# A change to a kernel

A Trainium2 kernel in Tile. Each change is traced through the code before it is run; then its result is given, and at the end why.

## The inputs

From the reference program:

~~~python
D_MODEL = 1024
BATCH = 1
SEQ = 256
DEPTH = 1
D_POOL = D_MODEL // 2
POOL_WINDOWS = (2, 4, 8, 16)
N_POOL_GROUPS = len(POOL_WINDOWS)
POOL_GROUP_DIM = D_POOL // N_POOL_GROUPS
V_HEAD_DIM = 64
N_HEADS = (D_MODEL // 2) // V_HEAD_DIM
D_ATTN = N_HEADS * V_HEAD_DIM
D_MIX = D_POOL + D_ATTN
QK_NOPE_DIM = 64
QK_ROPE_DIM = 32
QK_DIM = QK_NOPE_DIM + QK_ROPE_DIM
Q_LORA_RANK = D_MODEL // 4
KV_LORA_RANK = D_MODEL // 8
ROPE_THETA = 10000.0
Q_BLOCK = 128
D_IN_PROJ = D_POOL + Q_LORA_RANK + KV_LORA_RANK + QK_ROPE_DIM
N_EXPERTS = 32
TOP_K = 4
D_EXPERT = D_MODEL
SWIGLU_ALPHA = 1.702
SWIGLU_LIMIT = 7.0
MOE_BLOCK = 128
RMS_EPS = 1e-6
HEAD_DIM = 64
N_HEADS_2 = D_MODEL // HEAD_DIM
ML_HEADS = N_HEADS_2 // 4
FOX_HEADS = (N_HEADS_2 - ML_HEADS) // 2
MOBA_HEADS = N_HEADS_2 - ML_HEADS - FOX_HEADS
FOX_W = FOX_HEADS * HEAD_DIM
ML_W = ML_HEADS * HEAD_DIM
MOBA_W = MOBA_HEADS * HEAD_DIM
ML_CHUNK = 64
ML_CONV = 4
MOBA_BLOCK = 256
MOBA_TOPK = 3
ALIBI_MAX = 8.0
def setup_inputs(seed=0):
    out = dict(first_inputs(seed))
    for name, value in second_inputs(seed + 1).items():
        if name != "x":
            out[name + "_2"] = value
    return out
def setup_inputs(seed=0):
    import zlib
    import numpy as np
    out = dict(_drawn_inputs(seed))
    spreads = {}
    factors = {'b_gate_up': 8.0,
     'b_down': 8.0,
     'b_ada_2': 5.238,
     'norm1_g_2': 8.0,
     'norm2_g_2': 8.0,
     'fox_f_bias_2': 8.0,
     'fox_q_g_2': 8.0,
     'fox_k_g_2': 8.0,
     'ml_conv_b_2': 64.0,
     'ml_i_bias_2': 64.0,
     'ml_f_bias_2': 8.0,
     'ml_h_g_2': 53.041,
     'moba_q_g_2': 8.0,
     'moba_k_g_2': 8.0}
    for name, (base, spread) in spreads.items():
        noise = np.random.default_rng([zlib.crc32(name.encode()), seed]).standard_normal(out[name].shape)
        drawn = base * np.exp(spread * noise) if base else spread * noise
        out[name] = __import__('jax').numpy.asarray(drawn.astype(out[name].dtype))
    for name, factor in factors.items():
        out[name] = (out[name] * factor).astype(out[name].dtype)
    return out
~~~

## The kernel

This version passes the check below. Parts that the changes do not touch are left out, as marked.

~~~python
import math
from contextlib import contextmanager
import numpy as np
import concourse.bass as bass
import concourse.tile as tile
from concourse import mybir
from concourse._compat import with_exitstack
F32 = mybir.dt.float32
F32R = mybir.dt.float32r
BF = mybir.dt.bfloat16
I32 = mybir.dt.int32
U32 = mybir.dt.uint32
AF = mybir.ActivationFunctionType
OP = mybir.AluOpType
AX = mybir.AxisListType
PSUM = bass.MemoryType.PSUM
P = 128
T = 256
NT = 2
D = 1024
KD = 8
E = 32
# ... lines 23 to 27 left out
EPS = 1e-6
# ... lines 29 to 55 left out
RS = -1.0 / 8192
# ... lines 57 to 70 left out
NADA = 5
D1, D2 = 5, 6
class Net:
    def __init__(self, ctx, tc, a, out, dbg=None):
        self.tc, self.nc, self.a, self.out = tc, tc.nc, a, out
        self.dbg = dbg or {}
        self.const = ctx.enter_context(tc.tile_pool(name="const", bufs=1))
        self.ringp = ctx.enter_context(tc.tile_pool(name="ring", bufs=RING))
        self.depth = RING
        self.ps = ctx.enter_context(tc.tile_pool(name="ps", bufs=4, space=PSUM))
        self.loads, self.tiles = [], {}
        self.issued = self.released = 0
        self.uid = 0
    def dump(self, name, ap):
        if name in self.dbg:
            self.nc.sync.dma_start(self.dbg[name], ap)
# ... lines 87 to 98 left out
    def nm(self, s):
        self.uid += 1
        return f"{s}_{self.uid}"
    def tl(self, pool, shape, tag, bufs=1, dt=F32):
        return pool.tile(shape, dt, name=self.nm(tag), tag=tag, bufs=bufs)
    def acc(self):
        return self.ps.tile([P, 512], F32, name=self.nm("acc"), tag="acc", bufs=4)
    def tr(self):
        return self.ps.tile([P, 512], F32, name=self.nm("tr"), tag="tr", bufs=4)
    def plan(self, key, src, shape):
        self.loads.append((key, src, shape))
    def pump(self):
        while True:
# ... lines 112 to 115 left out
            key, src, shape = self.loads[self.issued]
# ... lines 117 to 165 left out
    def mm(self, out, l, r, start, stop):
        self.nc.tensor.matmul(out, lhsT=l, rhs=r, start=start, stop=stop, skip_group_check=True)
# ... lines 168 to 200 left out
        nc.scalar.activation(r, v, AF.Ln, bias=self.eps, scale=1.0)
        nc.scalar.activation(r, r, AF.Exp, bias=0.0, scale=-0.5)
        nc.vector.tensor_scalar(v, v, EPS, None, op0=OP.add)
# ... lines 204 to 210 left out
    def rsqrt(self, pool, v, n, tag, scale=1.0, eps=True):
        nc = self.nc
        y = self.tl(pool, [P, n], "rs" + tag, 2)
        t = self.tl(pool, [P, n], "rt" + tag, 2)
        if eps:
            nc.vector.tensor_scalar(v, v, scale, EPS, op0=OP.mult, op1=OP.add)
        nc.vector.tensor_scalar(t.bitcast(I32), v.bitcast(I32), 1, None, op0=OP.arith_shift_right)
        nc.vector.tensor_scalar(y.bitcast(I32), t.bitcast(I32), -1.0, 1597463007.0, op0=OP.mult, op1=OP.add)
        for i in range(3):
            if n == 1:
                nc.vector.scalar_tensor_tensor(t, y, v, y, op0=OP.mult, op1=OP.mult)
            else:
                nc.vector.tensor_tensor(t, y, y, op=OP.mult)
                nc.vector.tensor_tensor(t, t, v, op=OP.mult)
            nc.vector.scalar_tensor_tensor(y, t, (3.0, 12.0, 768.0)[i], y, op0=OP.subtract, op1=OP.mult)
        return y
    def meansq(self, dst, src, n, scratch):
        self.nc.scalar.activation(scratch, src, AF.Square, bias=0.0, scale=1.0 / math.sqrt(n), accum_out=dst)
    def rows_T(self, src, nk, k0, tt, hi, lo):
        nc = self.nc
        for g in range(0, nk, 4):
# ... lines 232 to 235 left out
            dh, dl = (d[:, k0 + g:k0 + g + 4, tt * P:(tt + 1) * P] for d in (hi, lo))
# ... lines 237 to 293 left out
    def constants(self):
        nc, a, c = self.nc, self.a, self.const
        self.eps = c.tile([P, 1], F32, name="eps")
# ... lines 297 to 300 left out
        for tt in range(NT):
# ... lines 302 to 308 left out
        self.ident = c.tile([P, P], F32, name="ident")
        nc.gpsimd.memset(self.ident, 1.0)
        nc.gpsimd.affine_select(self.ident, self.ident, pattern=[[1, P]], compare_op=OP.is_equal, fill=0.0, base=0,
                                channel_multiplier=-1)
# ... lines 313 to 384 left out
    def attention(self, pool, n, scores, bias_of, val, scale, finish, bank, between=None):
# ... lines 386 to 419 left out
    def head(self):
        nc, c = self.nc, self.const
        tl = self.tl
        with self.tc.tile_pool(name="hp", bufs=1, reuse_waits="tile") as hp:
            scr = tl(hp, [P, D], "scr", 1, BF)
# ... lines 425 to 428 left out
            ET = mybir.EngineType
# ... lines 430 to 545 left out
            def fill():
# ... lines 547 to 549 left out
                for n in range(2):
                    ps = [self.acc(), self.acc()]
# ... lines 552 to 589 left out
        nc, tl, a = self.nc, self.tl, self.a
# ... lines 591 to 593 left out
        self.bp = bp = tl(hp, [P, 512], "bp")
# ... lines 595 to 609 left out
        g_.tensor_tensor(bp, bp, psb, op=OP.mult)
    def pool_in(self, hp, H, rx, gain):
        nc, tl = self.nc, self.tl
# ... lines 613 to 621 left out
        for tt in range(NT):
# ... lines 623 to 625 left out
        nc, tl, mg = self.nc, self.tl, self.mg
# ... lines 627 to 640 left out
        for tt in range(NT):
            for g in range(4):
                self.mm(yp[tt][:, g * P:(g + 1) * P], dT[:, g, tt * P:(tt + 1) * P], wp[:, g, :], g == 0, g == 3)
        for tt in range(NT):
# ... lines 645 to 649 left out
    def ada_setup(self):
        nc, c = self.nc, self.const
        self.cs = c.tile([P, KD], F32, name="cs")
        v = self.vcol("c_2", 0, KD)
        nc.scalar.activation(self.cs, v, AF.Exp, bias=0.0, scale=-1.0)
        nc.vector.tensor_scalar(self.cs, self.cs, 1.0, None, op0=OP.add)
        nc.vector.reciprocal(self.cs, self.cs)
        nc.vector.tensor_tensor(self.cs, self.cs, v, op=OP.mult)
        self.mod = c.tile([P, 48], F32, name="mod")
        self.adan, self.aacc = 0, None
        self.mr = c.tile([P, 512], F32, name="mr")
    def ada_step(self, n):
        nc = self.nc
        for i in range(self.adan, self.adan + n):
            o, m, k, nk = ADA[i]
            first, last = i in GRPS, i + 1 in GRPS
            w = self.chunk(("ada", i)).rearrange("p a (b c) -> p (a b) c", c=512)
            if MODE[i] == "d":
                for j in range(4):
                    c = self.cs[:, k + j * nk // 4:k + j * nk // 4 + 1]
                    if first:
                        ins = nc.vector.tensor_scalar(w[:, j], w[:, j], c, None, op0=OP.mult)
                    else:
                        ins = nc.vector.scalar_tensor_tensor(w[:, j], w[:, j], c, self.aacc[1][:, j], op0=OP.mult, op1=OP.add)
                    self.tc.keep_in_program_order(ins)
                if not first:
                    self.release(self.aacc[0])
                self.aacc = ("ada", i), w
                if not last:
                    continue
            pieces = []
            if MODE[i] == "p":
                pieces.append((("ada", i), w, [self.cs[:, k + j * nk // 4:k + j * nk // 4 + 1] for j in range(4)]))
            if self.aacc and (last or MODE[i] == "p"):
                pieces.append((*self.aacc, [self.ones[:, 0:1]] * 4))
                self.aacc = None
            if first or MODE[i - 1] == "d":
                self.adap = self.tr()
                self.adas = True
            for x, (key, w, cs) in enumerate(pieces):
                for j in range(4):
                    ins = nc.tensor.matmul(self.adap[32 * j:32 * j + 32, :], lhsT=cs[j].to_broadcast([P, 32]), rhs=w[:, j],
                                           start=self.adas, stop=last and x == len(pieces) - 1, skip_group_check=True,
                                           tile_position=(0, 32 * j))
                    if j == 0:
                        self.tc.keep_in_program_order(ins)
                self.adas = False
                self.release(key)
            if last:
                nc.scalar.copy(self.mr, self.adap)
        self.adan += n
# ... lines 701 to 712 left out
    def late_constants(self):
        nc, c = self.nc, self.const
        self.ada_finish(0, 2048)
        self.gF = c.tile([P, D], F32, name="gF")
        nc.gpsimd.dma_start(self.gF, self.a["g_final"].rearrange("(o n) -> o n", o=1).to_broadcast([P, D]))
        self.A1 = c.tile([P, KD], F32, name="A1")
# ... lines 719 to 724 left out
    def rowbc(self, dst, colsl, scale=1.0):
# ... lines 726 to 733 left out
        tl = self.tl
# ... lines 735 to 739 left out
    def route_setup(self, hp):
        c, tl = self.const, self.tl
# ... lines 742 to 745 left out
        self.G, self.rk, self.sel = (c.tile([P, NT, E], F32, name=n) for n in ("G", "rk", "sel"))
# ... lines 747 to 761 left out
    def route_split(self, tt, n):
# ... lines 763 to 766 left out
        lo = nc.vector.tensor_tensor(self.hl[:, tt, sl], x, self.hh[:, tt, sl], op=OP.subtract)
# ... lines 768 to 770 left out
    def route(self, hp):
        nc, tl = self.nc, self.tl
        sel = self.sel
        lg, v8, i8, if8 = self.rt
        for tt in range(NT):
# ... lines 776 to 786 left out
            nc.vector.tensor_tensor(eq, self.iota_e[:, :, None].to_broadcast([P, E, 4]),
                                    if8[:, tt, None, 0:4].to_broadcast([P, E, 4]), op=OP.is_equal)
            nc.vector.tensor_reduce(out=sel[:, tt, :], in_=eq, axis=AX.X, op=OP.add)
        self.route_split(0, 1)
        p = self.tr()
        self.mm(p[:, 0:E], self.stri, sel[:, 0, :], True, True)
        self.mm(p[:, E:2 * E], self.ones, sel[:, 0, :], True, False)
        self.mm(p[:, E:2 * E], self.stri, sel[:, 1, :], False, True)
        nc.vector.scalar_tensor_tensor(self.rk, p[:, :2 * E].rearrange("p (a b) -> p a b", a=2), 1.0, sel, op0=OP.add,
                                       op1=OP.mult)
        self.dump("rk", self.rk)
    def gate_values(self, mp):
        nc, sel = self.nc, self.sel
# ... lines 800 to 803 left out
        keep = self.tc.keep_in_program_order
        keep(nc.vector.tensor_scalar(nv, v8[:, :, 0], -1.0, None, op0=OP.mult))
        for tt in range(NT):
            keep(nc.scalar.activation(ex[:, tt, :], lg[:, tt, :], AF.Exp, bias=nv[:, tt:tt + 1], scale=1.0))
        for tt in range(NT):
            keep(nc.vector.scalar_tensor_tensor(ex[:, tt, :], ex[:, tt, :], 1.0, sel[:, tt, :], op0=OP.mult, op1=OP.mult,
                                                accum_out=gs[:, tt:tt + 1]))
        nc.vector.reciprocal(gs, gs)
        for tt in range(NT):
            nc.vector.tensor_scalar(self.G[:, tt, :], ex[:, tt, :], gs[:, tt:tt + 1], None, op0=OP.mult)
        self.dump("G", self.G)
    def counts(self, mp):
        nc = self.nc
        p = self.tr()
        for tt in range(NT):
            self.mm(p[:, 0:E], self.ones, self.sel[:, tt, :], tt == 0, tt == 1)
# ... lines 820 to 827 left out
    def moe_biases(self):
        nc, g = self.nc, self.nc.gpsimd
        self.bb = self.const.tile([96, 2048], BF, name="bb")
        self.selb = self.const.tile([96, E], BF, name="selb")
# ... lines 832 to 835 left out
        bf = self.chunk(("bias",))
        o = self.bb
        keep = self.tc.keep_in_program_order
        keep(nc.scalar.copy(o, bf))
        for n in (64, 32):
            keep(nc.vector.tensor_tensor(bf[:n], bf[:n], o[:n], op=OP.subtract))
            keep(nc.scalar.copy(o[:n], bf[:n]))
    def moe(self):
        nc, c, tl = self.nc, self.const, self.tl
        with self.tc.tile_pool(name="mp", bufs=1, reuse_waits="tile") as mp, \
                self.tc.tile_pool(name="ep", bufs=1, side="right", reuse_waits="tile") as self.ep:
# ... lines 847 to 849 left out
            def gather(g):
                e0 = g * GRP
                Pm = tl(mp, [P, NT, GRP, CAP], "Pm", 1, F32R)
                for tt in range(NT):
                    nc.vector.tensor_tensor(Pm[:, tt], self.rk[:, tt, e0:e0 + GRP][:, :, None].to_broadcast([P, GRP, CAP]),
                                            self.iota_c[:, None, :].to_broadcast([P, GRP, CAP]), op=OP.is_equal)
# ... lines 856 to 860 left out
                def scale():
                    p = self.tr()
                    for tt in range(NT):
                        self.mm(p[:, :256], self.rf[:, tt:tt + 1].to_broadcast([P, P]), Ps[tt].bitcast(F32), tt == 0, tt == 1)
                    nc.scalar.copy(rg, p[:, :256])
                def part(p, k, i):
                    src = (self.hh, self.hl)[i]
                    for j in range(2):
                        for tt in range(NT):
                            self.mm(p[:, j * 256:(j + 1) * 256], src[:, tt, (k + j) * P:(k + j + 1) * P], Ps[tt],
# ... lines 871 to 875 left out
                if g == 0:
                    ps = [self.tr(), self.tr(), self.acc(), self.acc()]
                    for k in range(0, KD, 2):
                        part(ps[k // 2], k, 0)
                    scale()
                    for k in range(0, KD, 2):
                        part(ps[k // 2], k, 1)
                        evac(ps[k // 2], k)
                    self.gate_values(mp)
                else:
                    scale()
# ... lines 887 to 893 left out
                for tt in range(NT):
                    for s in range(2):
                        nc.vector.tensor_tensor(Pg[:, tt, :, s], Pm[:, tt],
                                                self.G[:, tt, e0:e0 + GRP][:, :, None].to_broadcast([P, GRP, CAP]),
                                                op=OP.mult)
                PG[g] = Pg
            def scat_T(g):
                Pg = PG.pop(g)
                s_ = tl(mp, [P, GRP, T], "ST", 2)
                for e in range(0, GRP, 2):
                    p = self.tr()
                    for j in range(2):
                        for tt in range(NT):
                            nc.tensor.transpose(p[:, j * T + tt * P:j * T + (tt + 1) * P],
                                                Pg[:, tt, e + j].rearrange("p a b -> p (a b)"), self.ident)
                    nc.vector.tensor_copy(s_[:, e:e + 2, :], p.rearrange("p (a b) -> p a b", a=2))
                ST[g] = s_
            def gate_up(e):
                g, i = divmod(e, GRP)
                pg, pu = self.acc(), self.acc()
# ... lines 914 to 921 left out
                for d, o in ((pg, 0), (pu, 1024)):
                    for s in range(2):
                        nc.tensor.matmul(d[64 * s:64 * s + 64, :], lhsT=self.selb[:, e:e + 1].to_broadcast([96, CAP]),
# ... lines 925 to 927 left out
            def down(e):
                act = pend[e]
                p = self.tr()
                for j in range(4):
                    nc.tensor.transpose(p[:, j * P:(j + 1) * P], act[:, j * P:(j + 1) * P], self.ident)
                aT = tl(mp, [P, 4, P], "aT", 1)
                nc.scalar.activation(aT.rearrange("p a b -> p (a b)"), p, AF.Copy, scale=0.5)
# ... lines 935 to 947 left out
                i = nc.scalar.copy(ys, pd)
                if e == E - 1:
                    self.tc.keep_in_program_order(i)
                pend[e] = ys
            def scatter(e, then=None):
                g, i = divmod(e, GRP)
                ys = pend.pop(e)
                for tt in range(NT):
                    for s in range(2):
# ... lines 957 to 960 left out
                        if then:
                            self.tc.keep_in_program_order(ins)
                            then(tt, s)
            def b_down():
                GT = tl(mp, [E, T], "Pm")
                p = self.tr()
                for tt in range(NT):
                    nc.tensor.transpose(p[:E, tt * P:(tt + 1) * P], self.G[:, tt, :], self.ident)
                nc.vector.tensor_copy(GT, p[:E, :T])
                for tt in range(NT):
                    for n in range(2):
# ... lines 972 to 974 left out
                        self.tc.keep_in_program_order(i)
                        d = self.x[:, tt, n * 512:(n + 1) * 512]
                        nc.vector.tensor_tensor(d, p, d, op=OP.add)
            bd = tl(mp, [E, D], "bd")
# ... lines 979 to 981 left out
            self.release(("bias",))
            for e in range(E):
# ... lines 984 to 992 left out
                    self.late_constants()
                if e % GRP == GRP - 2 and e // GRP + 1 < E // GRP:
                    gather(e // GRP + 1)
                    scat_T(e // GRP + 1)
                if e == 2:
                    b_down()
                if e == 19:
                    scatter(e)
# ... lines 1001 to 1010 stand in the diff
                self.meansq(s[:, 2 + h:3 + h], y[:, tt, sl], D, scr[:, sl])
            scatter(E - 1, sums)
            self.dump("x2", self.x)
    def swiglu(self, mp, pg, pu):
        nc = self.nc
        gc = mp.tile([P, 512], F32, name=self.nm("gc"), tag="gc", bufs=1)
        sg = mp.tile([P, 512], F32, name=self.nm("sg"), tag="sg", bufs=1)
        uc = mp.tile([P, 512], F32, name=self.nm("uc"), tag="uc", bufs=1)
        nc.vector.tensor_scalar(gc, pg, 7.0, None, op0=OP.min)
        nc.scalar.activation(sg, gc, AF.Tanh, scale=0.851)
# ... lines 1021 to 1024 left out
    def overflow(self, mp):
# ... lines 1026 to 1029 left out
        def piece(src):
            w = mp.tile([P, 512], F32, name=self.nm("ow"), tag="bd", bufs=1)
            nc.sync.dma_start(w, src)
            return w
        def expert(e):
            for tt in range(NT):
                aT = mp.tile([P, KD, P], F32, name=self.nm("oT"), tag="Pg", bufs=1)
                for n in range(2):
                    ps = [self.acc(), self.acc()]
                    for k in range(KD):
                        l = self.hT2[:, k, tt * P:(tt + 1) * P]
                        for i in range(2):
                            c = i * 1024 + n * 512
                            w = piece(wg[bass.ds(e, 1), k * P:(k + 1) * P, c:c + 512].rearrange("o p n -> p (o n)"))
                            self.mm(ps[i], l, w, k == 0, k == KD - 1)
                    gu = []
                    for i in range(2):
                        c = i * 1024 + n * 512
                        b = mp.tile([P, 512], F32, name=self.nm("ob"), tag=("aT", "ys")[i], bufs=1)
                        nc.sync.dma_start(b, bg[bass.ds(e, 1), c:c + 512].to_broadcast([P, 512]))
                        nc.vector.tensor_tensor(b, ps[i], b, op=OP.add)
                        gu.append(b)
                    act = self.swiglu(mp, gu[0], gu[1])
                    p = self.tr()
                    for j in range(4):
                        nc.tensor.transpose(p[:, j * P:(j + 1) * P], act[:, j * P:(j + 1) * P], self.ident)
                    nc.scalar.activation(aT[:, 4 * n:4 * n + 4, :].rearrange("p a b -> p (a b)"), p, AF.Copy, scale=0.5)
# ... lines 1057 to 1064 left out
        with tc.If(m > CAP):
            hT = self.tl(mp, [P, KD, T], "xg", 2)
            for tt in range(NT):
                h = self.tl(mp, [P, D], "Pg", 1)
                nc.vector.tensor_tensor(h, self.hh[:, tt, :], self.hl[:, tt, :], op=OP.add)
                nc.vector.tensor_scalar(h, h, self.rf[:, tt:tt + 1], None, op0=OP.mult)
                for g in range(0, KD, 4):
                    p = self.tr()
                    for j in range(4):
                        nc.tensor.transpose(p[:, j * P:(j + 1) * P], h[:, (g + j) * P:(g + j + 1) * P], self.ident)
                    nc.vector.tensor_tensor(hT[:, g:g + 4, tt * P:(tt + 1) * P], p.rearrange("p (a b) -> p a b", a=4),
                                            self.vcol("g_ffn_norm", g, 4)[:, :, None].to_broadcast([P, 4, P]), op=OP.mult)
            self.hT2 = hT
            with tc.For_i(0, E, 1) as e:
# ... lines 1079 to 1126 stand in the diff
            Xh = self.big([P, KD, T], F32R, "c")
            Xl = self.big([P, KD, T], F32R, "c")
# ... lines 1129 to 1147 stand in the diff
        def tl(shape, tag, bufs=1, dt=F32):
            return self.tl(bp, shape, tag, bufs, dt)
        def proj(name, n, p):
            for h in range(2):
                w = self.chunk((name, h))
                for q in range(2):
                    s = self.pre.pop(0) if self.pre else self.split(w[:, 2 * q:2 * q + 2, :], PIN)
                    for kk in range(2):
                        k = 4 * h + 2 * q + kk
                        for tt in range(NT):
                            l = (Xh[:, k, tt * P:(tt + 1) * P], Xl[:, k, tt * P:(tt + 1) * P])
# ... lines 1159 to 1162 left out
        def xs(name, n):
            p = [self.acc(), self.acc()]
# ... lines 1165 to 1170 left out
        def heads_T(p, out, gain):
            ms = tl([P, 2 * FOX], "ms", 2)
            sq = tl([P, NT, 384], "sq")
            for tt in range(NT):
                nc.scalar.activation(sq[:, tt, :], p[tt][:, :384], AF.Square, bias=0.0)
            nc.vector.tensor_reduce(out=ms, in_=sq.rearrange("p t (h d) -> p (t h) d", d=64), axis=AX.X, op=OP.add)
            r = self.rsqrt(bp, ms, 2 * FOX, "h", 1.0 / 64)
            for tt in range(NT):
                nc.vector.tensor_tensor(sq[:, tt, :].rearrange("p (h d) -> p h d", d=64),
                                        p[tt][:, :384].rearrange("p (h d) -> p h d", d=64),
                                        r[:, tt * FOX:(tt + 1) * FOX, None].to_broadcast([P, FOX, 64]), op=OP.mult)
                q = self.tr()
                for j in range(3):
                    nc.tensor.transpose(q[:, j * P:(j + 1) * P], sq[:, tt, j * P:(j + 1) * P], self.ident)
                qv = q[:, :384].rearrange("p (a b) -> p a b", a=3)
                if gain is None:
                    nc.scalar.copy(out[:, :, tt * P:(tt + 1) * P], qv)
                else:
                    nc.scalar.activation(out[:, :, tt * P:(tt + 1) * P], qv, AF.Copy, scale=gain)
        Yh = self.big([P, KD, T], F32R)
        Yl = self.big([P, KD, T], F32R)
        def to_Y(k, y, gain=None):
            p = self.tr()
            for tt in range(NT):
                nc.tensor.transpose(p[:, tt * P:(tt + 1) * P], y[:, tt, :], self.ident)
            if gain is not None:
                t = tl([P, T], "yt", 2)
                nc.vector.tensor_scalar(t, p[:, :T], gain, None, op0=OP.mult)
            else:
                t = p[:, :T]
            nc.scalar.copy(Yh[:, k, :], t)
# ... lines 1202 to 1208 stand in the diff
        def p_fv():
            p = xs("fv", 390)
            for tt in range(NT):
                nc.scalar.copy(fv[:, tt, :], p[tt][:, :384])
                nc.vector.tensor_tensor(z[:, tt, 0:6], p[tt][:, 384:390], self.rv[:, 32:38], op=OP.add)
        def p_mo():
            p = xs("mo", 264)
            for tt in range(NT):
                nc.scalar.activation(mo[:, tt, :], p[tt][:, 8:264], AF.Tanh, scale=0.5)
                nc.vector.tensor_tensor(it[:, tt, :], p[tt][:, 0:4], self.rv[:, 38:42], op=OP.add)
                nc.vector.tensor_tensor(z[:, tt, 6:10], p[tt][:, 4:8], self.rv[:, 42:46], op=OP.add)
        def gates():
# ... lines 1221 to 1223 left out
            nc.scalar.activation(e, e, AF.Exp, bias=0.0, scale=-1.0)
# ... lines 1225 to 1231 left out
                nc.vector.tensor_scalar(q, q, 2.0 / i, None, op0=OP.add)
            nc.vector.tensor_tensor(q, q, s, op=OP.mult)
            nc.vector.scalar_tensor_tensor(lf, z, 0.0, q, op0=OP.min, op1=OP.subtract)
            p = self.tr()
            self.mm(p[:, 0:10], self.tri, lf[:, 0, :], True, True)
            self.mm(p[:, 10:20], self.ones, lf[:, 0, :], True, False)
            self.mm(p[:, 10:20], self.tri, lf[:, 1, :], False, True)
            nc.vector.tensor_copy(cum, p[:, 0:20].rearrange("p (a b) -> p a b", a=2))
# ... lines 1240 to 1257 stand in the diff
                nc.vector.tensor_tensor(y.rearrange("p t (h d) -> p t h d", h=2), p, r, op=OP.mult)
                to_Y(k0 + h // 2, y)
            return f
        qT0, kT0, qT1, kT1 = (tl([P, 3, T], n) for n in ("qT0", "kT0", "qT1", "kT1"))
        mv = tl([P, NT, 256], "mv")
        bv = tl([P, NT, 384], "bv")
        qk = tl([P, 4, T], "q4", 3)
        def fox(between):
# ... lines 1266 to 1268 left out
            self.attention(bp, FOX, scores, lambda h: self.mask, lambda h, kt: fv[:, kt, h * 64:(h + 1) * 64], 1.0, fin(0),
                           self.tr, between)
        def conv():
            accs = [self.acc(), self.acc()]
            for h in range(2):
                w = self.chunk(("mqk", h))
                for q in range(2):
                    s = self.split(w[:, 2 * q:2 * q + 2, :], PIN)
                    for c in range(4):
                        o = accs[c // 2][:, (c % 2) * T:(c % 2 + 1) * T]
                        for kk in range(2):
                            k = 4 * h + 2 * q + kk
                            lh, ll = (t[:, kk, c * P:(c + 1) * P] for t in s)
                            self.mm(o, lh, Xh[:, k, :], k == 0 and c % 2 == 0, False)
                            self.mm(o, lh, Xl[:, k, :], False, False)
                            self.mm(o, ll, Xh[:, k, :], False, k == KD - 1)
# ... lines 1285 to 1289 left out
            for c in range(2):
                nc.scalar.copy(xc[:, 2 * c:2 * c + 2, 3:3 + T], accs[c].rearrange("p (a b) -> p a b", a=2))
            for c in range(4):
# ... lines 1293 to 1299 left out
                nc.scalar.activation(th, y, AF.Tanh, scale=0.5)
                nc.vector.scalar_tensor_tensor(y, th, 1.0, y, op0=OP.add, op1=OP.mult)
        def mlstm(between):
# ... lines 1303 to 1305 left out
            for h in range(ML):
# ... lines 1307 to 1310 left out
                nc.vector.tensor_tensor_reduce(out=s[:, :P], in0=p[:, :P], in1=self.mask[:, P:], scale=1.0, scalar=0.0,
                                               op0=OP.add, op1=OP.max, accum_out=g[:, 0:1])
                nc.vector.tensor_tensor_reduce(out=s[:, P:], in0=p[:, P:384], in1=self.mask, scale=1.0, scalar=0.0,
# ... lines 1314 to 1316 left out
                nc.scalar.activation(s[:, :P], s[:, :P], AF.Exp, bias=ng[:, 0:1], scale=1.0)
                nc.scalar.activation(s[:, P:], s[:, P:], AF.Exp, bias=ng[:, 1:2], scale=1.0)
# ... lines 1319 to 1326 left out
                for j in range(3):
                    nc.tensor.transpose(p[:, j * P:(j + 1) * P], s[:, j * P:(j + 1) * P], self.ident)
                t = tl([P, 384], "pt", 2)
                nc.scalar.copy(t, p[:, :384])
# ... lines 1331 to 1336 left out
                nc.scalar.copy(num[:, :, h, :], p[:, 0:P].rearrange("p (a b) -> p a b", a=2))
            em = tl([P, ML, NT], "em")
            nc.vector.tensor_tensor(em, gm, cum[:, :, 6:10].rearrange("p t h -> p h t"), op=OP.add)
            nc.scalar.activation(em, em, AF.Exp, bias=0.0, scale=-1.0)
# ... lines 1341 to 1345 left out
            nc.scalar.activation(sq, num, AF.Square, bias=0.0)
# ... lines 1347 to 1349 left out
            r = self.rsqrt(bp, msn.rearrange("p h t -> p (h t)"), ML * NT, "n", 1.0 / 64)
            f = tl([P, ML, NT], "f")
            nc.vector.scalar_tensor_tensor(f, r.rearrange("p (h t) -> p h t", t=2), 0.5 * RS, den, op0=OP.mult,
                                           op1=OP.mult)
            nc.vector.tensor_tensor(num, num, f.rearrange("p h t -> p t h")[:, :, :, None].to_broadcast([P, NT, ML, 64]),
# ... lines 1355 to 1359 left out
        def moba(between):
            self.attention(bp, MOBA, lambda h, p: qkmm(p, qT1, kT1, h // 2, (h % 2) * 64, True), lambda h: al[0][:, h, :],
                           lambda h, kt: bv[:, kt, h * 64:(h + 1) * 64], 1.0, fin(5), self.tr, between)
        def fill1():
            yield from conv()
            p = [self.acc(), self.acc()]
            yield from proj("mv", 256, p)
            for tt in range(NT):
                nc.scalar.copy(mv[:, tt, :], p[tt][:, :256])
        def fill2():
            for name, dst, gain in (("bq", qT1, self.qg[:, 1:2]), ("bk", kT1, None)):
                p = [self.acc(), self.acc()]
                yield from proj(name, 384, p)
                heads_T(p, dst, gain)
            p = [self.acc(), self.acc()]
            yield from proj("bv", 384, p)
            for tt in range(NT):
                nc.scalar.copy(bv[:, tt, :], p[tt][:, :384])
        al = []
        def slopes(n):
            if not al:
                al.append(tl([P, MOBA, T], "al"))
            for h in range(n, n + 2):
                i = nc.vector.scalar_tensor_tensor(al[0][:, h, :], self.dist, 2.0 ** (-8.0 * (h + 1) / MOBA), self.mask,
                                                   op0=OP.mult, op1=OP.add)
                self.tc.keep_in_program_order(i)
        def wo():
            po = [[self.acc(), self.acc()], [self.acc(), self.acc()]]
            for i in range(0, KD, 2):
                ws = []
                for k in range(i, i + 2):
# ... lines 1391 to 1398 stand in the diff
                self.free()
# ... lines 1400 to 1407 stand in the diff
        self.ada_step(16 - self.adan)
        p_mo()
        g1 = tl([P, D], "q4", 3)
        self.ada_finish(2048, 2048)
        self.rowbc(g1, self.mod[:, 16:24])
        gates()
        heads_T(xs("fq", 384), qT0, self.qg[:, 0:1])
        heads_T(xs("fk", 384), kT0, None)
        f1, f2 = fill1(), fill2()
        step = iter(range(100))
        def b1():
            take(f1, 3)
            self.ada_step(min(2, 20 - self.adan))
# ... lines 1421 to 1433 left out
    def ffn(self, bp, Xh, Xl, g2):
        nc = self.nc
        po = [[self.acc(), self.acc()], [self.acc(), self.acc()]]
        nb = FF // 256
        act = {}
        def up(b):
            ps = [self.tr(), self.tr()]
            for i, key in enumerate((("fg", b), ("fu", b))):
                w = self.chunk(key)
                for q in range(2):
                    wh, wl = self.pre.pop(0) if self.pre else self.split(w[:, 4 * q:4 * q + 4, :])
                    for j in range(2):
                        o = ps[j][:, i * T:(i + 1) * T]
                        for kk in range(4):
                            k = 4 * q + kk
                            lh, ll = wh[:, kk, j * P:(j + 1) * P], wl[:, kk, j * P:(j + 1) * P]
                            self.mm(o, lh, Xh[:, k, :], k == 0 and i == 0, False)
                            self.mm(o, lh, Xl[:, k, :], False, False)
                            self.mm(o, ll, Xh[:, k, :], False, k == KD - 1)
            ah = self.tl(bp, [P, 2, T], "q4", 3, F32R)
            al = self.tl(bp, [P, 2, T], ("qT0", "kT0")[b % 2], 1, F32R)
            act[b] = (ah, al)
            for j in range(2):
                pg, pu = ps[j][:, :T], ps[j][:, T:]
                th = self.tl(bp, [P, T], "yt", 2)
                nc.scalar.activation(th, pg, AF.Tanh, scale=0.5)
                nc.vector.scalar_tensor_tensor(th, th, 1.0, pg, op0=OP.add, op1=OP.mult)
                nc.vector.tensor_tensor(th, th, pu, op=OP.mult)
                nc.scalar.copy(ah[:, j, :], th)
                nc.vector.tensor_tensor(al[:, j, :], th, ah[:, j, :], op=OP.subtract)
        def down(b):
# ... lines 1465 to 1467 left out
            for j in range(2):
                nc.gpsimd.tensor_tensor(w[:, j, :], w[:, j, :], g2, op=OP.mult)
                ws.append(self.split(w[:, j, :]))
# ... lines 1471 to 1476 left out
        for b in range(nb):
            up(b)
            if b == 0:
                self.ada_finish(5120, 1024)
                self.rowbc(g2, self.mod[:, 40:48], 0.5)
# ... lines 1482 to 1484 left out
        for tt in range(NT):
# ... lines 1486 to 1490 left out
def build(ctx, tc, a, out, dbg=None, stop=None):
# ... lines 1492 to 1496 left out
    n.held = [l[0][0] in ("ada", "bias") for l in n.loads]
# ... lines 1498 to 1527 left out
~~~

## The check

Each version is built for the chip and then run in the instruction-level simulator with its race detector on. The run must end, and the outputs must be finite and agree with the reference within bounds. A version can fail by a data race, a semaphore race, a deadlock, NaN or inf, wrong values, a read of memory that it has not written, or a refusal by the build. The simulator fills memory that was never written with NaN and refuses most reads of bytes that still belong to an earlier tile. Tile gives a tile its slot at its first write; tiles of one tag take their slots in the order in which the code first writes them, while other ready work may be reordered; a deadlock over slots is found when the kernel is built.

## Change 1, to the kernel above

~~~diff
--- before.py
+++ after.py
@@ -1001,10 +1001,10 @@
                     self.overflow(mp)
             self.deepen(D2)
             self.y = self.big([P, NT, D])
-            self.s = self.const.tile([P, NT, 4], F32, name="sz")
+            self.s = [self.const.tile([P, 4], F32, name=self.nm("sz")) for tt in range(NT)]
             scr = tl(mp, [P, D], "gc", 1, BF)
             def sums(tt, h):
-                x, y, s = self.x, self.y, self.s[:, tt]
+                x, y, s = self.x, self.y, self.s[tt]
                 sl = slice(h * 512, (h + 1) * 512)
                 self.meansq(s[:, h:h + 1], x[:, tt, sl], D, scr[:, sl])
                 nc.vector.tensor_tensor(y[:, tt, sl], x[:, tt, sl], self.gF[:, sl], op=OP.mult)
@@ -1079,48 +1079,47 @@
                 n = nc.values_load(self.cnt[0:1, bass.ds(e, 1)], min_val=0, max_val=T)
                 with tc.If(n > CAP):
                     expert(e)
-    def row_scale(self, bp, r):
-        nc = self.nc
-        p = self.acc()
-        for tt in range(NT):
-            self.mm(p[:, tt * P:(tt + 1) * P], r[:, tt:tt + 1].to_broadcast([P, P]), self.ident, True, True)
-        t = self.tl(bp, [P, T], "rT")
-        nc.scalar.copy(t, p[:, :T])
-        return t
-    def modulate(self, bp, x, Xh, Xl, A, sh, scale):
-        nc = self.nc
-        ps = []
+    def scaled_rows(self, dst, src, r):
+        nc = self.nc
+        nc.scalar.activation(dst[:, :512], src[:, :512], AF.Copy, scale=r)
+        nc.vector.tensor_scalar(dst[:, 512:], src[:, 512:], r, None, op0=OP.mult)
+    def modulate(self, bp, xn, Xh, Xl, A, sh):
+        nc = self.nc
         for k in range(0, KD, 2):
             p = self.tr().rearrange("p (a b) -> p a b", a=2)
             for j in range(2):
                 for tt in range(NT):
-                    nc.tensor.transpose(p[:, j, tt * P:(tt + 1) * P], x[:, tt, (k + j) * P:(k + j + 1) * P], self.ident)
-            ps.append(p)
-        r = scale()
-        for k in range(0, KD, 2):
+                    nc.tensor.transpose(p[:, j, tt * P:(tt + 1) * P], xn[tt][:, (k + j) * P:(k + j + 1) * P], self.ident)
             t = self.tl(bp, [P, 2, T], "ht", 2)
-            for j in range(2):
-                c = k + j
-                nc.vector.scalar_tensor_tensor(t[:, j], ps[k // 2][:, j], A[:, c:c + 1], r, op0=OP.mult, op1=OP.mult)
-                nc.scalar.activation(Xh[:, c, :], t[:, j], AF.Identity, bias=sh[:, c:c + 1], scale=1.0)
-                nc.vector.scalar_tensor_tensor(Xl[:, c, :], t[:, j], sh[:, c:c + 1], Xh[:, c, :], op0=OP.add, op1=OP.subtract)
+            nc.vector.tensor_scalar(t[:, 0], p[:, 0], A[:, k:k + 1], sh[:, k:k + 1], op0=OP.mult, op1=OP.add)
+            nc.scalar.activation(t[:, 1], p[:, 1], AF.Identity, bias=sh[:, k + 1:k + 2], scale=A[:, k + 1:k + 2])
+            dh, dl = (d[:, k:k + 2, :] for d in (Xh, Xl))
+            nc.scalar.copy(dh, t)
+            nc.vector.tensor_tensor(dl, t, dh, op=OP.subtract)
     def block2(self):
         nc, x, tl = self.nc, self.x, self.tl
+        ET = mybir.EngineType
         with self.tc.tile_pool(name="bp", bufs=1, reuse_waits="tile") as bp:
             s, y = self.s, self.y
-            v = tl(bp, [P, NT, 2], "vz")
-            nc.vector.tensor_tensor(v, s[:, :, 0:4:2], s[:, :, 1:4:2], op=OP.add)
-            nc.vector.tensor_scalar(v[:, :, 0], v[:, :, 0], EPS, None, op0=OP.add)
-            nc.vector.scalar_tensor_tensor(v[:, :, 1], v[:, :, 0], EPS, v[:, :, 1], op0=OP.mult, op1=OP.add)
-            r = self.rsqrt(bp, v.rearrange("p a b -> p (a b)"), 2 * NT, "z", eps=False).rearrange("p (a b) -> p a b", a=NT)
-            nc.vector.tensor_scalar(r, r, RS, None, op0=OP.mult)
+            v = [tl(bp, [P, 2], "vz", 2) for tt in range(NT)]
+            r1 = []
+            for tt in range(NT):
+                nc.vector.tensor_tensor(v[tt], s[tt].rearrange("p (a b) -> p a b", a=2)[:, :, 0],
+                                        s[tt].rearrange("p (a b) -> p a b", a=2)[:, :, 1], op=OP.add)
+                nc.vector.tensor_scalar(v[tt][:, 0:1], v[tt][:, 0:1], EPS, None, op0=OP.add)
+                nc.vector.scalar_tensor_tensor(v[tt][:, 1:2], v[tt][:, 0:1], EPS, v[tt][:, 1:2], op0=OP.mult, op1=OP.add)
+                r = self.rsqrt(bp, v[tt], 2, "z", eps=False)
+                nc.vector.tensor_scalar(r, r, RS, None, op0=OP.mult)
+                self.scaled_rows(y[:, tt], y[:, tt], r[:, 1:2])
+                r1.append(r)
+            for tt in range(NT):
+                nc.gpsimd.tensor_scalar(x[:, tt, :], x[:, tt, :], r1[tt][:, 0:1], None, op0=OP.mult)
+                nc.gpsimd.tensor_tensor(x[:, tt, :], x[:, tt, :], self.gF, op=OP.mult)
+            self.dump("xf", x)
             Xh = self.big([P, KD, T], F32R, "c")
             Xl = self.big([P, KD, T], F32R, "c")
-            self.modulate(bp, y, Xh, Xl, self.A1, self.mod[:, 0:8], lambda: self.row_scale(bp, r[:, :, 1]))
-            for tt in range(NT):
-                nc.scalar.activation(x[:, tt, :], y[:, tt, :], AF.Copy, scale=r[:, tt, 0:1])
-            self.dump("xf", x)
             self.ada_step(NADA)
+            self.modulate(bp, [y[:, tt] for tt in range(NT)], Xh, Xl, self.A1, self.mod[:, 0:8])
             g2 = self.tl(bp, [P, D], "g2")
             self.mixer(bp, Xh, Xl, g2)
             self.dump("x3", x)
@@ -1129,19 +1128,20 @@
             A2 = self.tl(bp, [P, KD], "A2")
             nc.vector.scalar_tensor_tensor(A2, self.mod[:, 32:40], 1.0, self.vcol("norm2_g_2", 0, KD), op0=OP.add,
                                            op1=OP.mult)
-            def scale():
-                scr = tl(bp, [P, D], "scr", 1, BF)
-                s = tl(bp, [P, NT, 2], "vy")
-                v = tl(bp, [P, NT], "vx")
+            scr = tl(bp, [P, D], "scr", 1, BF)
+            xn = []
+            for tt in range(NT):
+                s = tl(bp, [P, 2], "vz", 2)
+                v = tl(bp, [P, 1], "sz", 2)
                 for h in range(2):
-                    for tt in range(NT):
-                        self.meansq(s[:, tt, h:h + 1], x[:, tt, h * 512:(h + 1) * 512], D, scr[:, :512])
-                nc.vector.scalar_tensor_tensor(v, s[:, :, 0], EPS, s[:, :, 1], op0=OP.add, op1=OP.add)
-                r = self.rsqrt(bp, v, NT, "w", eps=False)
+                    self.meansq(s[:, h:h + 1], x[:, tt, h * 512:(h + 1) * 512], D, scr[:, :512])
+                nc.vector.scalar_tensor_tensor(v, s[:, 0:1], EPS, s[:, 1:2], op0=OP.add, op1=OP.add)
+                r = self.rsqrt(bp, v, 1, "w", eps=False)
                 nc.vector.tensor_scalar(r, r, RS, None, op0=OP.mult)
-                self.ada_step(24 - self.adan)
-                return self.row_scale(bp, r)
-            self.modulate(bp, x, Xh, Xl, A2, self.mod[:, 24:32], scale)
+                xn.append(tl(bp, [P, D], "q4", 3))
+                self.scaled_rows(xn[tt], x[:, tt, :], r)
+            self.ada_step(4)
+            self.modulate(bp, xn, Xh, Xl, A2, self.mod[:, 24:32])
             self.ffn(bp, Xh, Xl, g2)
     def mixer(self, bp, Xh, Xl, g2):
         nc, x = self.nc, self.x
@@ -1202,7 +1202,8 @@
             nc.vector.tensor_tensor(Yl[:, k, :], t, Yh[:, k, :], op=OP.subtract)
         z = tl([P, NT, 10], "z")
         it = tl([P, NT, 4], "it")
-        rT = tl([P, T], "rT")[0:10]
+        rT = tl([20, P + T], "rT", 1, F32R)
+        sel = tl([20, 10], "sel", 1, F32R)
         fv = tl([P, NT, 384], "v")
         mo = tl([P, NT, 256], "mo")
         cum = tl([P, NT, 10], "cum")
@@ -1240,18 +1241,23 @@
             cb = tl([P, NT, 10], "cb")
             nc.vector.tensor_scalar(cb[:, :, 0:6], cum[:, :, 0:6], -1.0, None, op0=OP.mult)
             nc.vector.tensor_tensor(cb[:, :, 6:10], it, cum[:, :, 6:10], op=OP.subtract)
+            ch = tl([P, NT, 10], "ch", 1, F32R)
+            cs = tl([P, NT, 20], "cs")
+            nc.vector.tensor_copy(ch, cb)
+            nc.vector.tensor_copy(cs[:, :, 0:10], ch)
+            nc.vector.tensor_tensor(cs[:, :, 10:20], cb, ch, op=OP.subtract)
+            nc.vector.tensor_tensor(sel, self.ident[0:20, 0:10], self.ident[0:20, 10:20], op=OP.add)
             p = self.tr()
             for tt in range(NT):
-                nc.tensor.transpose(p[:10, tt * P:(tt + 1) * P], cb[:, tt, :], self.ident)
-            nc.vector.tensor_copy(rT, p[:10, :T])
-        sel = lambda i: self.ident[0:10, i:i + 1].to_broadcast([10, P])
+                nc.tensor.transpose(p[:20, tt * P:(tt + 1) * P], cs[:, tt, :], self.ident)
+            nc.vector.tensor_copy(rT[:, 0:P], p[:20, 0:P])
+            nc.vector.tensor_copy(rT[:, P:], p[:20, :T])
         def qkmm(p, qT, kT, pr, b, last):
             q, k = qT[b:b + 64, pr], kT[b:b + 64, pr]
             self.mm(p[:, 0:P], q[:, 0:P], k[:, 0:P], True, last)
             self.mm(p[:, P:384], q[:, P:T], k, False, last)
         def add_row(p, i, start):
-            self.mm(p[:, 0:P], sel(i), rT[:, 0:P], start, True)
-            self.mm(p[:, P:384], sel(i), rT, False, True)
+            self.mm(p[:, 0:384], sel[:, i:i + 1].to_broadcast([20, P]), rT, start, True)
         def fin(k0):
             def f(h, p, r):
                 y = tl([P, NT, P], "yp", 2)
@@ -1391,8 +1397,8 @@
                     w = self.chunk(("wo2", i))[:, k % 2, :]
                     nc.gpsimd.tensor_tensor(w, w, g1, op=OP.mult)
                     ws.append(self.split(w, PIN))
-                for n in range(2):
-                    for tt in range(NT):
+                for tt in range(NT):
+                    for n in range(2):
                         for k in range(i, i + 2):
                             l = (Yh[:, k, tt * P:(tt + 1) * P], Yl[:, k, tt * P:(tt + 1) * P])
                             self.mm3(po[tt][n], l, [t[:, n * 512:(n + 1) * 512] for t in ws[k - i]], k == 0, k == KD - 1)
@@ -1400,8 +1406,8 @@
                 yield
             w = self.chunk(("fg", 0))
             self.pre = [self.split(w[:, 4 * q:4 * q + 4, :]) for q in range(NPRE2)]
-            for n in range(2):
-                for tt in range(NT):
+            for tt in range(NT):
+                for n in range(2):
                     d = self.x[:, tt, n * 512:(n + 1) * 512]
                     nc.vector.tensor_tensor(d, po[tt][n], d, op=OP.add)
         p_fv()
~~~

### Trace

1. Hunks in order.
 - `self.s` becomes two `[P, 4]` const tiles, and `sums` indexes the list.
 - `row_scale` (one `acc` bank, tag `rT`) goes and `scaled_rows` (ACT and DVE halves) comes.
 - `modulate` uses one `tr` bank per pair of k and writes `ht`, Xh, Xl.
 - `block2` start: tags `vz` (2), `rsz`, `rtz`; y is scaled in place; x is scaled on GpSimd; `ada_step(NADA)` moves ahead of `modulate`.
 - `block2` end: tags `vz`, `sz`, `rsw`, `rtw`; two `q4` tiles; `ada_step(4)`.
 - `rT` becomes `[20, 384]` F32R and `sel` `[20, 10]` F32R; `ch` and `cs` are new.
 - `add_row` is one matmul.
 - The two `wo` loops swap tt and n.

2. Do the two const tiles share one slot in a bufs=1 pool? Each has a fresh name from `self.nm("sz")`. The passing line `self.G, self.rk, self.sel = (c.tile(..., name=n) ...)` keeps three live tiles made by one expression and told apart only by name, so the two new tiles also get separate storage. `sums` writes columns h and 2+h for h=0,1, so all four are filled for both tt.

3. Statistics. The view `"p (a b) -> p a b", a=2` at `[:, :, 0]` gives columns 0 and 2, and at `[:, :, 1]` columns 1 and 3. The sum is (mean x², mean y²), shape `[P, 2]` on all operands. Then v0 += EPS and v1 = v0·EPS + v1, as before. In `rsqrt` the three steps multiply by -2, -4 and -512: (1-3), (4-12) and (256-768) over a running factor of 1, -2, 16. The product is -8192, and RS undoes it. Both r tiles stay live until the GpSimd loop; `rsz` has 2 slots for 2 calls.

4. Is the normalised value the same? `scaled_rows(y[:, tt], y[:, tt], r[:, 1:2])` scales columns 0..511 on ACT and 512..1023 on DVE, same address in and out with full overlap, elementwise. The 2-port hazard concerns shifted overlap; here shift is zero. x becomes x·r0·gF, equal to the former y·r0. Reading x rather than y matters, because y is already scaled; the code does read x. GpSimd touches only SBUF here: x, r and gF.

5. `modulate`. p is `[P, 2, T]`; j=0,1 and tt=0,1 fill 512 columns. `t[:, 0] = p·A[k] + sh[k]` on DVE; `t[:, 1]` on ACT with scale A[k+1] and bias sh[k+1]. Both halves are written before `nc.scalar.copy(dh, t)`, and dl = t - dh. Shapes are `[P, 2, T]` throughout; k=0, 2, 4, 6 cover all 8. ACT and DVE both read bank p in different columns, which would collide if simultaneous; Tile serialises two engines on one bank within a tensor, so this costs time only.

6. Can `tr` slots deadlock with `ada_step(NADA)` ahead? A step covers four pieces of 512 columns, and five steps can leave `adap` open. That holds 1 of 4 `tr` banks. `modulate` now needs one bank at a time, released after its two readers, so 3 remaining banks suffice. The old form held 4 at once.

7. Can the moved `ada_step` wait on y? y's last reader is now the transposes after it. The bodies of `big`, `chunk`, `pump` and `deepen` are left out, so slot sharing between y and the ring cannot be followed. Xh and Xl were already requested before `ada_step` in the old text; only their first writes moved. No printed line closes a cycle, though this place remains open.

8. Second norm. `ada_step(4)` against `24 - self.adan`: the mixer takes `16 - self.adan`, then `min(2, 20 - self.adan)` per call of b1. A2 reads mod 32:40, columns 4096..5119, hence steps up to 20 must be done; 24-20=4. The loop calls beyond are unseen, but A2's use agrees with 20. The last group then closes before `modulate`, and g2 is built later in `ffn`.

9. `s` is `[P, 2]` tag `vz`, v `[P, 1]` tag `sz`. `rsqrt` with n=1 uses v as pointer scalar: y·v·y, correct. v = (s0+EPS)+s1. The `xn` tiles are 4096 bytes, the same as `q4` tiles `[P, 4, T]`. Two of three slots are held; qk and g1 have their last uses in the mixer. `ffn` takes its first ah in the third slot, and later ones after the transposes release `xn`.

10. `rT`. `ch` is cb rounded to F32R; cs 0:10 is ch and 10:20 is cb-ch. Each transpose gives `p[:20, tt*P...]`, both written before the reads. rT 0:128 receives keys 0..127; 128:384 receives keys 0..255. This matches the former two outputs, `[0:P]` and `[P:384]`. `sel` row k, column i is 1 for k=i and k=i+10, so the matmul adds high and low parts; K=20 on both operands and both are F32R. The residual is rounded again, a second-order error.

11. `add_row` flags. With start=True, one matmul clears the bank and overwrites all 384 columns; with False it adds onto `qkmm`'s 384 columns. Both cases agree with the old pair. 384 fp32 is 1536 bytes, within a bank. The old lambda `sel(i)` has no printed caller besides `add_row`. All `rT` and `sel` bytes are written in `gates()`, called before the heads.

12. `wo`. Each `po[tt][n]` has its own `acc` bank; k==0 starts and k==7 stops each, whatever the n/tt nesting. The residual additions touch disjoint slices of x.

13. Space: `rT` grows 512 bytes, and `ch`, `cs`, `sel` add about 280 before padding; `vy` and `vx` go. Growth is small and the total cannot be formed.

14. Weighing: no fault follows from printed lines. The riskiest new access is the single F32R `add_row` over the duplicated key row, closed by the copies `rT[:, 0:P]` and `rT[:, P:]`. The residual risk is a slot cycle around the moved `ada_step(NADA)` with y still live. The forecast is a pass.

Verdict before the run: it passes the check (chance of passing: 80 in 100).

### Result

The version passed the check.

## Why change 1 passed

A near version deadlocked:

~~~text
DeadlockException: Deadlock detected!
Tile tr_1294_5830 (needed by I-5831, InstMatmult from kernel.py::691) is waiting for a slot of tag 'tr' of pool 'ps' (bufs=4); all of that tag's slots are held by tr_1290_5810, tr_1291_5815, tr_1292_5820, tr_1293_5825.
Tile w_1322_5934 (needed by I-5935, InstDMACopy from kernel.py::132) is waiting for a slot of tag 'w' of pool 'ring' (bufs=9); all of that tag's slots are held by w_1258_5652, w_1259_5658, w_1275_5746, w_1276_5752, w_1278_5756, w_1319_5928, w_1320_5930, w_1321_5932, wp_1273_5730.
If the tiles on a line above must be live at the same time, raise bufs= for their tag or give some of them another tag.
[cut]
~~~

From that version to this one (the hunks that bear on the fault; 7 others are left out):

~~~diff
--- before.py
+++ after.py
@@ -1080,49 +1080,45 @@
                 with tc.If(n > CAP):
                     expert(e)
-    def row_scale(self, bp, r):
-        nc = self.nc
-        p = self.acc()
-        for tt in range(NT):
-            self.tc.keep_in_program_order(nc.tensor.matmul(p[:, tt * P:(tt + 1) * P], lhsT=r[:, tt:tt + 1].to_broadcast([P, P]),
-                                                           rhs=self.ident, start=True, stop=True))
-        t = self.tl(bp, [P, T], "rT")
-        nc.scalar.copy(t, p[:, :T])
-        return t
-    def modulate(self, bp, x, Xh, Xl, A, sh, scale):
-        nc = self.nc
-        ps = []
+    def scaled_rows(self, dst, src, r):
+        nc = self.nc
+        nc.scalar.activation(dst[:, :512], src[:, :512], AF.Copy, scale=r)
+        nc.vector.tensor_scalar(dst[:, 512:], src[:, 512:], r, None, op0=OP.mult)
+    def modulate(self, bp, xn, Xh, Xl, A, sh):
+        nc = self.nc
         for k in range(0, KD, 2):
             p = self.tr().rearrange("p (a b) -> p a b", a=2)
             for j in range(2):
                 for tt in range(NT):
-                    nc.tensor.transpose(p[:, j, tt * P:(tt + 1) * P], x[:, tt, (k + j) * P:(k + j + 1) * P], self.ident)
-            ps.append(p)
-        r = scale()
-        for k in range(0, KD, 2):
+                    nc.tensor.transpose(p[:, j, tt * P:(tt + 1) * P], xn[tt][:, (k + j) * P:(k + j + 1) * P], self.ident)
             t = self.tl(bp, [P, 2, T], "ht", 2)
-            for j in range(2):
-                c = k + j
-                nc.vector.scalar_tensor_tensor(t[:, j], ps[k // 2][:, j], A[:, c:c + 1], r, op0=OP.mult, op1=OP.mult)
-                nc.scalar.activation(Xh[:, c, :], t[:, j], AF.Identity, bias=sh[:, c:c + 1], scale=1.0)
-                nc.vector.scalar_tensor_tensor(Xl[:, c, :], t[:, j], sh[:, c:c + 1], Xh[:, c, :], op0=OP.add, op1=OP.subtract)
+            nc.vector.tensor_scalar(t[:, 0], p[:, 0], A[:, k:k + 1], sh[:, k:k + 1], op0=OP.mult, op1=OP.add)
+            nc.scalar.activation(t[:, 1], p[:, 1], AF.Identity, bias=sh[:, k + 1:k + 2], scale=A[:, k + 1:k + 2])
+            dh, dl = (d[:, k:k + 2, :] for d in (Xh, Xl))
+            nc.scalar.copy(dh, t)
+            nc.vector.tensor_tensor(dl, t, dh, op=OP.subtract)
     def block2(self):
         nc, x, tl = self.nc, self.x, self.tl
+        ET = mybir.EngineType
         with self.tc.tile_pool(name="bp", bufs=1, reuse_waits="tile") as bp:
             s, y = self.s, self.y
-            v = tl(bp, [P, NT, 2], "vz")
-            nc.vector.tensor_tensor(v, s[:, :, 0:4:2], s[:, :, 1:4:2], op=OP.add)
-            nc.vector.tensor_scalar(v[:, :, 0], v[:, :, 0], EPS, None, op0=OP.add)
-            nc.vector.scalar_tensor_tensor(v[:, :, 1], v[:, :, 0], EPS, v[:, :, 1], op0=OP.mult, op1=OP.add)
-            r = self.rsqrt(bp, v.rearrange("p a b -> p (a b)"), 2 * NT, "z", eps=False).rearrange("p (a b) -> p a b", a=NT)
-            nc.vector.tensor_scalar(r, r, RS, None, op0=OP.mult)
+            v = [tl(bp, [P, 2], "vz", 2) for tt in range(NT)]
+            r1 = []
+            for tt in range(NT):
+                nc.vector.tensor_tensor(v[tt], s[tt].rearrange("p (a b) -> p a b", a=2)[:, :, 0],
+                                        s[tt].rearrange("p (a b) -> p a b", a=2)[:, :, 1], op=OP.add)
+                nc.vector.tensor_scalar(v[tt][:, 0:1], v[tt][:, 0:1], EPS, None, op0=OP.add)
+                nc.vector.scalar_tensor_tensor(v[tt][:, 1:2], v[tt][:, 0:1], EPS, v[tt][:, 1:2], op0=OP.mult, op1=OP.add)
+                r = self.rsqrt(bp, v[tt], 2, "z", eps=False)
+                nc.vector.tensor_scalar(r, r, RS, None, op0=OP.mult)
+                self.scaled_rows(y[:, tt], y[:, tt], r[:, 1:2])
+                r1.append(r)
+            for tt in range(NT):
+                nc.gpsimd.tensor_scalar(x[:, tt, :], x[:, tt, :], r1[tt][:, 0:1], None, op0=OP.mult)
+                nc.gpsimd.tensor_tensor(x[:, tt, :], x[:, tt, :], self.gF, op=OP.mult)
+            self.dump("xf", x)
             Xh = self.big([P, KD, T], F32R, "c")
             Xl = self.big([P, KD, T], F32R, "c")
-            def scale1():
-                self.ada_step(NADA)
-                return self.row_scale(bp, r[:, :, 1])
-            self.modulate(bp, y, Xh, Xl, self.A1, self.mod[:, 0:8], scale1)
-            for tt in range(NT):
-                nc.scalar.activation(x[:, tt, :], y[:, tt, :], AF.Copy, scale=r[:, tt, 0:1])
-            self.dump("xf", x)
+            self.ada_step(NADA)
+            self.modulate(bp, [y[:, tt] for tt in range(NT)], Xh, Xl, self.A1, self.mod[:, 0:8])
             g2 = self.tl(bp, [P, D], "g2")
             self.mixer(bp, Xh, Xl, g2)
~~~

The place most easily broken is the `tr` tag, which has four slots. `modulate` now transposes a pair of k, reads that bank into `t`, and moves to the next. `self.ada_step(NADA)` stands before it, and the scale factors come from `self.rsqrt` and are applied by `scaled_rows`, with no matmul.

The near version filled four `tr` tiles in `ps` and only then called `scale1`, which ran `self.ada_step(NADA)` and `row_scale`. The message shows this: `tr_1294_5830`, needed by an `InstMatmult`, waits while `tr_1290_5810` to `tr_1293_5825` hold all four slots. Those four are freed only by reads that need `r`, which is the product of a `row_scale` matmul wrapped in `keep_in_program_order`. The first matmul of each ada piece is kept in order too, so `row_scale` likely stood behind the one that lacked a bank. The stuck `w` load in the ring is likely a consequence, since an ada chunk that feeds a matmul is released only after it.

The kernel before the change also called `ada_step` inside `scale` with four banks held, in the second norm. There `row_scale` used plain `self.mm`, which could go ahead of the ada matmuls and free the banks.

The deciding rule, four slots per tag all held, comes from the message and from `bufs=4`; the ordering comes from the code.

On a chip. No chip run of this version is shown, and a pass in the simulator leaves that open.

The trace in hindsight. The forecast was right. Step 6 decided it: one `tr` bank at a time in `modulate`, where "The old form held 4 at once". It did not name the second half of the near failure, a kept-in-order matmul that produces the scale.

Step 3 is false in "multiply by -2, -4 and -512". The middle factor is 4 - 12 = -8, and -2 · -8 · -512 = -8192; its running factor 16 and its product are right.

Steps 6 and 8 lean on the unprinted `ADA` and `GRPS`. Step 7 left the slot sharing of y and the ring open, and the pass settles that the build finds no cycle there.

To carry over. When a helper holds every slot of a PSUM tag while a callback computes its scale, check whether that callback takes another slot of the tag and whether the matmul that yields the scale is kept in program order behind it.
